# A change to a kernel

A Trainium2 kernel in raw Bass. Each change is traced through the code before it is run; then its result is given, and at the end why.

## The inputs

From the reference program:

~~~python
D_MODEL = 1024
BATCH = 1
SEQ = 512
DEPTH = 1
DEC_BATCH = 8
DEC_SEQ = 1
PAST_LEN = 2048
PAGE_SIZE = 128
F32 = jnp.float32
EPS = 1e-6
N_META = 16
N_BRANCH = 4
BRANCH_W = D_MODEL // N_BRANCH
HA = 4
DVA = BRANCH_W // HA
DQA = DVA // 2
QBLK = 128
HB = 4
DKB = BRANCH_W // HB
DVB = BRANCH_W // HB
RET_CHUNK = 128
ROPE_BASE = 10000.0
WC = BRANCH_W
HC = 4
BWC = WC // HC
CONV_W = 4
LRU_C = 8.0
HD = 4
DVD = BRANCH_W // HD
DKD = DVD // 2
GLA_RANK = 16
GLA_TAU = 16.0
GLA_CHUNK = 16
N_GROUPS = 4
EXP_PER_GROUP = 4
N_EXPERTS = N_GROUPS * EXP_PER_GROUP
TOP_K_IN = 2
D_EXPERT = 256
SPLITS = (HA * 2 * DQA, HA * 2 * DQA, HA * DVA,
          HB * DKB, HB * DKB, HB * DVB, HB * DVB,
          WC, WC,
          HD * DKD, HD * DKD, HD * DVD, HD * DVD, GLA_RANK)
IN_W = sum(SPLITS)
kernel_name = 'hybrid_diffattn_retention_rglru_gla_hmoe_step'
~~~

The reference program's inputs, by name, type and shape:

~~~text
x_prompt: float32 [1, 512, 1024]
x_sample: float32 [8, 1, 1024]
cache_k_a: float32 [1, 160, 128, 4, 64]
cache_v_a: float32 [1, 160, 128, 4, 64]
state_ret: float32 [1, 8, 4, 64, 64]
state_lru_h: float32 [1, 8, 256]
state_lru_conv: float32 [1, 8, 3, 256]
state_gla: float32 [1, 8, 4, 32, 64]
page_table: int32 [8, 16]
meta: float32 [16, 1024]
norm1: float32 [1, 1024]
w_in: float32 [1, 1024, 3088]
qn: float32 [1, 32]
kn: float32 [1, 32]
lam: float32 [1, 4, 32]
an: float32 [1, 64]
rn: float32 [1, 64]
conv_w: float32 [1, 4, 256]
conv_b: float32 [1, 256]
lru_wa: float32 [1, 4, 64, 64]
lru_ba: float32 [1, 256]
lru_wx: float32 [1, 4, 64, 64]
lru_bx: float32 [1, 256]
lru_lam: float32 [1, 256]
gla_w2: float32 [1, 16, 128]
gla_b: float32 [1, 128]
gn: float32 [1, 64]
w_branch: float32 [1, 4, 256, 1024]
w_merge: float32 [1, 1024, 4096]
b_merge: float32 [1, 4096]
w_out: float32 [1, 1024, 1024]
norm2: float32 [1, 1024]
rg_w: float32 [1, 1024, 4]
rg_b: float32 [1, 4]
re_w: float32 [1, 1024, 16]
re_b: float32 [1, 16]
ex_w1: float32 [1, 16, 1024, 256]
ex_w3: float32 [1, 16, 1024, 256]
ex_w2: float32 [1, 16, 256, 1024]
~~~

## The kernel

This version passes the check below. Parts that the changes do not touch are left out, as marked.

~~~python
from contextlib import ExitStack
import concourse.bass as bass
from concourse import mybir
F32 = mybir.dt.float32
I32 = mybir.dt.int32
ALU = mybir.AluOpType
ACT = mybir.ActivationFunctionType
X = mybir.AxisListType.X
P = 128
DM = 1024
KT = DM // P
META, SEQ, DEC = 16, 512, 8
# ... lines 13 to 15 left out
N = SEQ + DEC
HN = N // 2
NB = 5
# ... lines 19 to 22 left out
HALF = PAGES // 2
# ... lines 24 to 26 left out
NE = 16
QUADS, ROUNDS = 4, 3
CAP = 32 * ROUNDS
TILES = QUADS * ROUNDS
OVER = 10
FAR = 4096
RB = N // NB
WCH = 1280
RING = 6
# ... lines 36 to 43 left out
C_DT = C_SIN + T
# ... lines 45 to 49 left out
C_LT = C_EPS + 1
C_IO = C_LT + P
C_W = C_IO + 16
# ... lines 53 to 76 left out
BANK = {name: 2 * (i % 2) for i, name in enumerate(PROJ[:FIRST])}
# ... lines 78 to 107 left out
def program(nc, w_in, w_mg, w_dp, w_out, w_13, w_2, x_d, n2_d, xT_d, const_d, vec_d, ret0_d, gla0_d, kc, vc, pt, o):
    with ExitStack() as ctx:
        def sb(name, cols, dt=F32):
# ... lines 111 to 119 left out
        cst = sb("cst", C_W)
        vec = sb("vec", V_W)
        xn = sb("xn", KT * T)
        ring = sb("ring", RING * WCH)
# ... lines 124 to 142 left out
        gtab = ctx.enter_context(nc.sbuf_tensor("gtab", [P, 3 * (TILES + 2 * OVER)], I32))
        ps = ctx.enter_context(nc.psum_tensor("ps", [P, 8, 512], F32))
# ... lines 145 to 157 left out
        ident = cc(C_ID, P)
# ... lines 159 to 161 left out
        acc = view(qk, 0, KT, N)
# ... lines 163 to 189 left out
        sc = small[:, 136:200]
        qbc = view(sgd, 0, DEC, 256)
        S = view(sgd, 2048, DEC, SLOTS, 8)
# ... lines 193 to 211 left out
        hTr, hgT, hsq = view(tmp, 0, KT, N), view(xn, 0, KT, N), view(cst, C_DT, 4, N)
        rw32, ms32, fold32, n2c = view(g0, 0, KT, 32), view(g0, 256, 32), view(g0, 288, 32), view(g0, 320, KT)
# ... lines 214 to 217 left out
        rt = view(ea, 100, 20, NB, 4)
        f12 = view(dr, 0, 2, NB, 4, 4)
        f1, f2, sel, pos = [view(dr, 80 * i, NB, 4, 4) for i in range(4)]
        ecnt, eov, eend, edel = [view(dr, 400 + 16 * i, NE) for i in range(4)]
        ecmp, etab, ebase, thr = view(dr, 464, OVER, NE), view(dr, 624, NE), view(dr, 640, NE), view(dr, 656, 4)
        pos_f, tab_f = view(dr, 660, 10), view(dr, 670, OVER + 1)
        g_w, slots = view(dr, 880, TILES + 2 * OVER), view(dr, 912, P)
        row_f, tile_f, tokid = view(dr, 690, 10), view(dr, 700, 10), view(dr, 710, NB)
        io_row, io_tile = view(dr, 720, P), view(dr, 720 + P, TILES + OVER + 1)
        n_t = TILES + OVER
        oh_row, oh_tile = view(ring, 0, 10, P), view(ring, 10 * P, 2, NB, n_t)
        steps, marks = view(ring, 10 * (P + n_t), 10, n_t + 1), view(ring, 10 * (P + 2 * n_t + 1), 4, NB, n_t)
        from_row, to_row, to_row2 = [gtab[:, i * (n_t + OVER):(i + 1) * (n_t + OVER)] for i in range(3)]
# ... lines 231 to 240 left out
        yb = [view(cst, C_COS + i * DM, 2, 512) for i in range(ROUNDS)]
        yb3 = view(cst, C_COS, ROUNDS, DM)
# ... lines 243 to 263 left out
        kv_ld = [[sem(f"kv_ld{half}{u}") for u in range(2)] for half in range(2)]
# ... lines 265 to 269 left out
        la_z, s_dv = sem("la_z"), sem("s_dv")
        vb_ld, msk_ok = sem("vb_ld"), sem("msk_ok")
        gla_t, gla_v, g_exp, g_so_ev = sem("gla_t"), sem("gla_v"), sem("g_exp"), sem("g_so_ev")
        d_raw = sem("d_raw")
        wo, wo_free, ld_x2 = sem("wo"), sem("wo_free"), sem("ld_x2")
# ... lines 275 to 281 stand in the diff
        m_w = [sem(f"m_w{i}") for i in range(STREAM)]
        m_xe, m_yst = [sem(f"m_xe{i}") for i in range(ROUNDS)], [sem(f"m_yst{i}") for i in range(ROUNDS)]
        m_t, m_ta, m_td, m_h1, m_si, m_h = [sem(f"m_{k}") for k in ("t", "ta", "td", "h1", "si", "h")]
        m_ht, m_htev, m_y, m_ya, m_yd, m_use = [sem(f"m_{k}") for k in ("ht", "htev", "y", "ya", "yd", "use")]
        o_go, o_ld, o_st, o_sh = sem("o_go"), sem("o_ld"), sem("o_st"), sem("o_sh")
        o_pe, o_act, o_dve, o_row = sem("o_pe"), sem("o_act"), sem("o_dve"), sem("o_row")
        dch, ach, pch, outs = sem("dch"), sem("ach"), sem("pch"), sem("outs")
# ... lines 289 to 303 left out
        def fold(a, w):
            return a.rearrange("p (a b) -> p a b", a=2)
# ... lines 306 to 308 left out
        def half_of(c, h):
            s0 = c % RING * WCH + 512 * h
            return ring[:, s0:s0 + 512]
        def key_unit(x):
            j, u = x // 2, x % 2
            b, half = j // 2, j % 2
            s0, s1 = ((0, 4), (4, HALF + half))[u]
# ... lines 316 to 318 left out
        def _(sp):
# ... lines 320 to 327 left out
            def chunk(c):
# ... lines 329 to 338 left out
                sp.dma_start(ring[:, s * WCH:s * WCH + n], src).then_inc(w_ld[s], 16)
            def cache(j):
                b, half, is_v = j % 16 // 2, j % 2, j // 16
                src = vc if is_v else kc
                row = scr_v[b:b + 1, 0:256] if is_v else scr_qk[b:b + 1, 256:512]
                for u in range(2):
                    slots = range(4 * u, 4 * u + 4)
# ... lines 346 to 351 left out
                    for g, page in zip(slots, pages):
                        sp.dma_start(kvb[half][:, g, :], src[bass.ds(page, 1), :, :].rearrange("a p c -> (a p) c"))\
                          .then_inc(kv_ld[half][u], 16)
# ... lines 355 to 365 left out
            sp.dma_start(cst[:, :], const_d).then_inc(ld_c, 16)
# ... lines 367 to 410 left out
            sp.dma_start(hTr, xT_d[:, :, META:T]).then_inc(ld_x2, 16)
            sp.dma_start(n2c, n2_d.rearrange("a (k p) -> p (a k)", p=P), allow_slow_non_contiguous=True).then_inc(ld_x2, 16)
            chunks_to(c, len(CH))
            def weights(n):
                q, j = n // 12, n % 12
                four = slice(4 * q, 4 * q + 4)
                if j < KT:
                    src = w_13[four, :, j, :]
                else:
                    half, f = (j - KT) // 2, (j - KT) % 2
                    src = w_2[four, :, f, half * 512:(half + 1) * 512]
# ... lines 422 to 432 left out
            def residual(b):
                sp.wait_ge(tt_a, NB + b + 1)
                sp.dma_start(o["y"][b * RB:(b + 1) * RB, :], hres[b]).then_inc(y_out, 16)
            sp.wait_ge(br_ok, 4)
            sp.wait_ge(rs_out, 16)
# ... lines 438 to 444 stand in the diff
                sp.wait_ge(tt_a, b + 1)
                sp.dma_start(scr_x[b * RB:(b + 1) * RB, :], tk[b]).then_inc(xs_ok, 16)
            for b in range(3):
                residual(b)
# ... lines 449 to 462 left out
            with sp.If(n_over > 0):
                with sp.Fori(0, n_over) as i:
                    sp.wait_ge(o_go, i + 1)
                    e = sp.value_load(itab[0:1, bass.ds(i, 1)], min_val=0, max_val=NE - 1)
# ... lines 467 to 470 left out
        def _(pe):
            def loaded(c):
                pe.wait_ge(w_ld[c % RING], 16 * (c // RING + 1))
            def wsl(c, k, n=P):
                s = c % RING * WCH
                return ring[:, s + k * P:s + k * P + n]
# ... lines 477 to 481 left out
            def stat(name, lhsT, srcs, hw):
                bk = BANK[name]
# ... lines 484 to 567 left out
            def transposes(s):
# ... lines 569 to 575 left out
                for b in range(i + 2):
                    rows = P if b <= i else META
                    bk, c0 = wt_at(b)
# ... lines 579 to 672 left out
            for name in PROJ[AT["AK1"] + 1:AT["DA"] + 1]:
                t = AT[name]
                kind, i = name[:-1], name[-1]
# ... lines 676 to 704 left out
            def branch_tile(n, m):
                name = f"P{n}{m}"
                bk = BANK[name]
# ... lines 708 to 714 left out
            def product(j, q):
# ... lines 716 to 735 left out
                bk = {1: 0, 6: 2, 7: 1, 5: 3, 2: 0, 4: 2, 3: 3}[j]
# ... lines 737 to 750 left out
            def sample_values(j):
                b, half = j // 2, j % 2
# ... lines 753 to 755 left out
                for u in range(2):
                    pe.wait_ge(kv_ld[half][u], (80 if half and u else 64) * (DEC + b + 1))
                    for s in range(4 * u, ns if u else 4):
                        g = 32 * (s % 4)
                        mm = pe.matmul(ps[g:g + H, 4 + b % 2, 0:256], W[:, b, half * HALF + s, :], kvb[half][:, s, :],
                                       start=(half == 0 and s < 4), stop=(half == 1 and s >= ns - 4),
                                       tile_position=(0, g))
                    mm.then_inc(v_used, 1)
            def sample_sums():
                pe.wait_ge(sr_ok, DEC)
                for b in range(DEC):
                    g = 32 * (b % 4)
                    mm = pe.matmul(ps[g:g + H, 4, b // 4 * 256:(b // 4 + 1) * 256], fold4, sgrp[:, b, :], start=True, stop=True,
                                   tile_position=(0, g))
# ... lines 770 to 800 left out
            def gla_keys():
# ... lines 802 to 807 left out
                pe.transpose(ps[0:META, 7, 256:256 + P], kdm, ident).then_inc(gla_t, 1)
# ... lines 809 to 863 left out
            def slot_of(p, at):
# ... lines 865 to 871 left out
                if (p, at) == (1, 4):
                    pe.wait_ge(*s_mx)
                    pe.transpose(ps[0:64, 4, 0:P], mx, ident).then_inc(s_mxt[0], 1)
                if (p, at) == (1, 9):
                    pe.wait_ge(*s_mx1)
                    pe.matmul(ps[:, 5, 0:64], mxb, cst[0:64, C_ID:C_ID + 64], start=True, stop=True).then_inc(s_mxm[0], 1)
# ... lines 878 to 884 left out
            for q, (n, m) in enumerate(PAIRS):
                p = q + 1
                for at in range(8):
                    if (n, m) in STATS and STATS[n, m][0] == at:
                        if n == "D":
                            pe.wait_ge(d_raw, 4)
                            stat("DOS", cc(C_B32, P), [dsq[:, t, :] for t in range(2)], HN)
                        else:
                            pe.wait_ge(pj_free, EV["DOS"] + 1)
                            for t in range(2):
                                pe.wait_ge(a_raw, t + 3)
                                stat(f"AOS{t}", cc(C_B64, P), [osq[:, t, :]], HN)
# ... lines 897 to 905 left out
                branch_tile(n, m + 1)
                slot_of(p, 9)
            def out_tile(m):
                if m < 2:
# ... lines 910 to 916 stand in the diff
                        loaded(c)
                    if m == 0:
# ... lines 919 to 941 stand in the diff
                bk = (0, 2, 6)[n % 3]
                for k in range(KT):
                    mm = pe.transpose(ps[0:RB, bk + k // 4, (k % 4) * P:(k % 4 + 1) * P], src[:, k, b * RB:(b + 1) * RB], ident)
                mm.then_inc(tt_t, 1)
# ... lines 946 to 950 left out
            rows_of(hgT, 0, 0)
            pe.wait_ge(lg_a, 1)
            pe.wait_ge(lg_d, 1)
            for b in range(NB):
                mm = pe.matmul(ps[0:RB, 4, b * 32:(b + 1) * 32], lgT[:, b * RB:(b + 1) * RB], fold32, start=True, stop=True)
            mm.then_inc(lgm[0], 1)
            for b in range(1, NB):
                rows_of(hgT, b, b)
            rows_of(hTr, 0, NB)
            pe.wait_ge(sel_ok, 1)
            selm = sel[0:RB].rearrange("p b g e -> p b (g e)")
            every = cst[0:RB, C_ONE:C_ONE + P]
            rank = ps[0:RB, 4, 0:NB * NE].rearrange("p (b e) -> p b e", b=NB)
            pe.matmul(rank, cst[0:RB, C_LT:C_LT + RB], selm, start=True, stop=False)
            for b in range(NB - 1):
                pe.matmul(rank[:, b + 1:, :], every[:, 0:RB], selm[:, b:b + 1, :].to_broadcast([RB, NB - 1 - b, NE]),
                          start=False, stop=(b == NB - 2))
# ... lines 968 to 984 stand in the diff
                    pe.wait_ge(m_ta if u % 2 else m_td, (u - 3) // 2 + 1)
                if h == 0:
                    pe.wait_ge(m_xe[i % ROUNDS], 16 * (i // ROUNDS + 1))
                for k in range(4):
                    mm = pe.transpose(ps[:, 3 + u % 3, k * P:(k + 1) * P], xe[i % ROUNDS][:, (4 * h + k) * P:(4 * h + k + 1) * P], ident)
# ... lines 990 to 993 left out
            def hidden_one(i, k):
                for g in range(4):
                    rows = slice(32 * g, 32 * g + 32)
                    mm = pe.matmul(ps[rows, i % ROUNDS, :], xeT[i % (2 * ROUNDS)][:, k, rows], slot[(i // ROUNDS * 12 + k) % STREAM][:, g, :],
                                   start=(k == 0), stop=(k == KT - 1), tile_position=(0, 32 * g))
# ... lines 999 to 1040 left out
            def outputs(q, r):
                i = ROUNDS * q + r
                pe.wait_ge(m_htev, i + 1)
                for n in range(2):
                    if i:
                        pe.wait_ge(m_yd if n else m_ya, i)
                    for f in range(2):
                        w = weights(12 * q + KT + 2 * n + f)
                        for g in range(4):
                            rows = slice(32 * g, 32 * g + 32)
                            mm = pe.matmul(ps[rows, 6 + n, :], hT[r][:, f, rows], w[:, g, :], start=(f == 0), stop=(f == 1),
                                           tile_position=(0, 32 * g))
# ... lines 1053 to 1056 left out
            pe.wait_ge(tt_a, 2 * NB)
# ... lines 1058 to 1082 left out
            with pe.If(n_over > 0):
                pe.wait_ge(m_ya, TILES)
                pe.wait_ge(m_yd, TILES)
# ... lines 1086 to 1106 left out
        def _(act):
            link = Chain(act, ach)
            act.dma_start(vec[:, 0:V_BM], vec_d[:, 0:V_BM]).then_inc(ld_n, 16)
            for k in range(KT):
# ... lines 1111 to 1113 left out
                act.activation(xsq[:, k % 7, :], xraw[:, k, :], ACT.Square).then_inc(x_sq, 1)
# ... lines 1115 to 1117 left out
            act.activation(fold(rstd, HT), bank2(2, HT), ACT.Sqrt, bias=eps0, scale=1.0 / DM).then_inc(xsd, 1)
# ... lines 1119 to 1124 left out
            act.activation(sc[:, 3:5], sc[:, 1:3], ACT.Exp).then_inc(lam_e, 1)
            link(act.activation(sc[:, 24:26], vv(V_LL, 2), ACT.Abs))
            act.activation(sc[:, 26:28], sc[:, 24:26], ACT.Exp, scale=-1.0).then_inc(lam_e, 1)
# ... lines 1128 to 1135 left out
            def copy(name, dst, w, func=ACT.Copy, **kw):
                act.activation(fold(dst, w), pair(name, w), func, **kw).then_inc(pj_free, 1)
# ... lines 1138 to 1201 left out
            for name in PROJ[:AT["DA"] + 1]:
                t = AT[name]
                kind, i = name[:-1], (int(name[-1]) if name[-1].isdigit() else 0)
                beside(name, 0)
                if kind in ("AQ", "AK"):
# ... lines 1207 to 1209 left out
                    act.activation(asq[:, j, :], aqk[:, j, :], ACT.Square).then_inc(a_sq, 1)
# ... lines 1211 to 1248 left out
                elif name == "DA":
                    b = ready(name)
                    act.activation(fold(das, HT), ps[:, b:b + 2, 0:HT], ACT.Copy).then_inc(pj_free, 1)
# ... lines 1252 to 1256 left out
                elif kind == "CI":
                    copy(name, ri[:, i, :], HT, ACT.Sigmoid, bias=vv(V_BX + i))
                    if i == 1:
                        act.wait_ge(pj_free, t + 1)
                        act.wait_ge(conv_ok, 3)
                        for t2 in range(2):
                            link(act.activation(th[:, t2, :], aa[:, t2, :], ACT.Tanh, scale=sc[:, 20 + t2:21 + t2]))
                            act.activation(aa[:, t2, :], aa[:, t2, :], ACT.Exp, scale=sc[:, 20 + t2:21 + t2]).then_inc(c_act, 1)
# ... lines 1265 to 1291 left out
            def ret_means():
                for t in range(2):
                    copy(f"BMEAN{t}", bsd[:, t, :], HN)
                act.activation(fold(dg[:, 0, :], HT), pair("LA", HT), ACT.Identity, bias=vv(V_GB)).then_inc(pj_free, 1)
                for t in range(2):
                    act.wait_ge(b_cen, t + 1)
                    act.activation(bn[:, t, :], brv[:, 2 + t, :], ACT.Square).then_inc(b_sq, 1)
# ... lines 1299 to 1310 left out
            for q, (n, m) in enumerate(PAIRS):
# ... lines 1312 to 1317 left out
                act.activation(sgtv[:, 0, 0:HN], ps[:, 0, 0:HN], ACT.Copy).then_inc(g_a, 1)
# ... lines 1319 to 1343 left out
                if p == 7:
# ... lines 1345 to 1347 left out
                    for g in range(2):
                        act.activation(dsq[:, g, :], brv[:, 6 + g, :], ACT.Square).then_inc(d_raw, 1)
                if p == 11:
                    act.wait_ge(s_av, 2)
                    for t in range(2):
                        for hh_ in range(2):
                            r = slice(64 * hh_, 64 * hh_ + 64)
                            cols = ps[r, 5, :].rearrange("p (u t b h) -> p u t b h", u=2, t=2, b=4)[:, :, t, :, 2 * t + hh_]
                            ins = act.activation(brv[r, t, SEQ:N].rearrange("p (u b) -> p u b", u=2), cols, ACT.Copy)
                        ins.then_inc(a_raw, 1)
                    for t in range(2):
                        act.wait_ge(a_raw, 2)
                        act.activation(osq[:, t, :], brv[:, t, :], ACT.Square).then_inc(a_raw, 1)
                act.wait_ge(g_a, 5 * q + 5)
                for h in range(2):
                    act.wait_ge(mg_used, 2 * p - 1 + h)
                    projection(n, m + h, h)
            act.activation(sc[:, 54:55], eps, ACT.Sqrt)
# ... lines 1366 to 1374 stand in the diff
                           bias=eps[0:RB, :]).then_inc(r2, 1)
            def normed(b):
                act.wait_ge(tt_t, b + 1)
                bk = (0, 2, 6)[b % 3]
                act.activation(fold(tk[b], 512), ps[0:RB, bk:bk + 2, :], ACT.Copy, scale=sc[0:RB, 40 + b:41 + b]).then_inc(tt_a, 1)
            act.wait_ge(r1, 2)
            act.activation(rt[0:RB, 0, :, :], rt[0:RB, 0, :, :], ACT.Exp).then_inc(r2, 1)
# ... lines 1382 to 1384 left out
            act.activation(rt[0:RB, 1, :, 0:1], rt[0:RB, 1, :, 0:1], ACT.Exp).then_inc(r2, 1)
            for b in range(2, NB):
                normed(b)
            for b in range(NB):
                act.wait_ge(tt_t, NB + b + 1)
                bk = (0, 2, 6)[(NB + b) % 3]
                act.activation(fold(hres[b], 512), ps[0:RB, bk:bk + 2, :], ACT.Copy).then_inc(tt_a, 1)
# ... lines 1392 to 1398 left out
            act.wait_ge(g_ok, 1)
            def out_copy(i):
# ... lines 1401 to 1403 left out
                act.activation(yb[i % ROUNDS][:, 0, :], ps[:, 6, :], ACT.Copy, scale=g_w[:, i:i + 1]).then_inc(m_ya, 1)
# ... lines 1405 to 1420 left out
            with act.If(n_over > 0):
                act.wait_ge(m_yst[0], 32 * QUADS)
                with act.Fori(0, n_over) as i:
# ... lines 1424 to 1428 left out
                    act.activation(yb[0][:, 0, :], ps[:, 6, :], ACT.Copy, scale=g_w[:, TILES:TILES + 1]).then_inc(o_act, 1)
        @block.vector
        def _(dve):
            link = Chain(dve, dch)
            tt, ts, stt = dve.tensor_tensor, dve.tensor_scalar, dve.scalar_tensor_tensor
# ... lines 1434 to 1442 left out
            for k in range(KT):
                dve.wait_ge(ld_x[k // 2], 16)
                ts(xgv[:, k, :], xraw[:, k, :], vv(V_N1 + k), None, ALU.mult).then_inc(xg_ok, 1)
# ... lines 1446 to 1459 left out
            for k in range(KT):
                if k == 4:
                    scaled("AK0")
                stt(xnv[:, k, :], xraw[:, k, :], vv(V_N1 + k), rstd, ALU.mult, ALU.mult).then_inc(xn_ok, 1)
# ... lines 1464 to 1468 left out
            dve.tensor_reduce(sc[:, 1:3], lp, X, ALU.add).then_inc(par, 1)
# ... lines 1470 to 1485 left out
            stt(sc[:, 20:22], q, -16.0, z, ALU.mult, ALU.add).then_inc(par, 1)
# ... lines 1487 to 1493 left out
            def causal_max(s):
                h, i = head_block(s)
                n = META + P * (i + 1)
                for m in range(2):
# ... lines 1498 to 1502 left out
                    if i < 3:
                        dve.tensor_reduce(nb, main[:, 0:k], X, ALU.max, negate=True).then_inc(smx, 1)
                    else:
# ... lines 1506 to 1509 left out
                        tt(nb, sc[:, 38:39], sc[:, 39:40], ALU.min).then_inc(smx, 1)
# ... lines 1511 to 1545 left out
            def sample_scores(x):
                kb, row = key_unit(x)
                dve.wait_ge(k_mul, x + 1)
                dve.tensor_reduce(row, kb.rearrange("p s (m d) -> p s m d", d=32), X, ALU.add).then_inc(k_used, 1)
# ... lines 1550 to 1582 left out
            for r in range(10):
# ... lines 1584 to 1591 left out
                if r == 7:
# ... lines 1593 to 1595 left out
                    stt(th[:, :, :], xc[:, :, :], 1.0, th[:, :, :], ALU.add, ALU.mult).then_inc(c_q, 1)
# ... lines 1597 to 1666 left out
            def max_rows():
                dve.wait_ge(*s_mxt)
                link(dve.tensor_reduce(mx1, ps[0:64, 4, 0:P], X, ALU.max))
                ts(mxb, cst[0:64, C_ONE:C_ONE + P], mx1, None, ALU.mult).then_inc(s_mx1[0], 1)
            def minus_max():
                dve.wait_ge(*s_mxm)
                link(dve.tensor_copy(Mb.rearrange("p b m -> p (b m)"), ps[:, 5, 0:64]))
                tt(S, S, Mb.unsqueeze(2).to_broadcast([P, DEC, SLOTS, 8]), ALU.subtract).then_inc(s_sub[0], 1)
# ... lines 1675 to 1730 left out
            def adds(q, k):
                n, m = PAIRS[q]
                c11, c12, c21, c22 = [sgtv[:, i, j * HN:(j + 1) * HN] for i in range(2) for j in range(2)]
                if k == "U":
                    dve.wait_ge(pj, AT[f"X6{n}{m}"] + 1)
                    dve.wait_ge(g_a, 5 * q + 1)
                    tt(c12, ps[:, 2, 0:HN], c11, ALU.add).then_inc(g_v, 1)
                if k == "V":
# ... lines 1739 to 1741 left out
                    tt(c21, ps[:, 1, 0:HN], c12, ALU.add).then_inc(g_v, 1)
                if k == "22":
                    dve.wait_ge(pj, AT[f"X5{n}{m}"] + 1)
                    dve.wait_ge(g_v, 7 * q + 2)
                    tt(c22, ps[:, 3, 0:HN], c21, ALU.add).then_inc(g_v, 1)
                    tt(c12, ps[:, 3, 0:HN], c12, ALU.add).then_inc(g_v, 1)
                if k == "21":
                    dve.wait_ge(pj, AT[f"X2{n}{m}"] + 1)
                    tt(c11, ps[:, 0, 0:HN], c11, ALU.add).then_inc(g_v, 1)
                    dve.wait_ge(pj, AT[f"X4{n}{m}"] + 1)
                    dve.wait_ge(g_v, 7 * q + 3)
                    tt(c21, ps[:, 2, 0:HN], c21, ALU.add).then_inc(g_v, 1)
                if k == "12":
                    dve.wait_ge(pj, AT[f"X3{n}{m}"] + 1)
                    dve.wait_ge(g_v, 7 * q + 4)
                    tt(c12, ps[:, 3, 0:HN], c12, ALU.add).then_inc(g_v, 1)
# ... lines 1758 to 1860 left out
            def merge(m):
# ... lines 1862 to 1865 left out
                tt(acc[:, m, :], acc[:, m, :], p_, ALU.add).then_inc(mg_used, 1)
# ... lines 1867 to 1882 left out
            io = cst[:, C_IO:C_IO + NE]
            link(dve.tensor_tensor_scan(io_row, cc(C_ONE, P), cc(C_ONE, P), -1.0, ALU.mult, ALU.add))
            link(ts(io_tile, io_row[:, 0:TILES + OVER + 1], float(P), None, ALU.mult))
            link(ts(etab, io, 32.0, None, ALU.mult))
            link(stt(etab.rearrange("p (g e) -> p g e", g=4), io[:, 0:4].unsqueeze(2).to_broadcast([P, 4, 4]),
                     float((TILES - 4) * 32), etab.rearrange("p (g e) -> p g e", g=4), ALU.mult, ALU.add))
            link(ts(ebase, etab, -1.0, float(TILES * P - 3 * CAP), ALU.mult, ALU.add))
            link(ts(thr, io[:, 0:4], float(P), float(CAP), ALU.mult, ALU.add))
            link(dve.tensor_reduce(tokid[:, 0:1], cc(C_LT, P), X, ALU.add))
            link(ts(tokid[:, 0:1], tokid[:, 0:1], -1.0, float(P - 1), ALU.mult, ALU.add))
            for b in range(NB - 1, -1, -1):
# ... lines 1894 to 1910 stand in the diff
            dve.wait_ge(r1, 1)
            link(tt(l_, ps[R, 4, 0:NB * 32].rearrange("p (b n) -> p b n", b=NB)[:, :, 0:20],
                    rstd2.unsqueeze(2).to_broadcast([RB, NB, 20]), ALU.mult))
# ... lines 1914 to 1958 stand in the diff
            link(dve.tensor_reduce(eov, over4, X, ALU.add))
            link(dve.tensor_tensor_scan(eend, cst[:, C_ONE:C_ONE + NE], eov, 0.0, ALU.mult, ALU.add))
            link(tt(edel, eend, eov, ALU.subtract))
            link(stt(edel, edel, float(P), ebase, ALU.mult, ALU.add))
            link(ts(where, rank, 32.0, None, ALU.is_ge))
# ... lines 1964 to 1971 stand in the diff
            link(dve.tensor_reduce(pos_f[R, :], f12[R].rearrange("p n b g e -> p (n b) (g e)"), X, ALU.add))
            tt(steps[R], pos_f[R, :].unsqueeze(2).to_broadcast([RB, 10, TILES + OVER + 1]),
               io_tile[R].unsqueeze(1).to_broadcast([RB, 10, TILES + OVER + 1]), ALU.is_ge).then_inc(idx2_ok, 1)
# ... lines 1975 to 2007 stand in the diff
                  .then_inc(m_td, 1)
            def h_mult(i):
                dve.wait_ge(m_si, i + 1)
                tt(hm[i % ROUNDS], si[i % ROUNDS], ps[:, i % ROUNDS, 256:512], ALU.mult).then_inc(m_h, 1)
# ... lines 2012 to 2014 left out
            def out_copy(i):
# ... lines 2016 to 2018 left out
                ts(yb[i % ROUNDS][:, 1, :], ps[:, 7, :], g_w[:, i:i + 1], None, ALU.mult).then_inc(m_yd, 1)
# ... lines 2020 to 2037 left out
            with dve.If(n_over > 0):
                dve.wait_ge(m_yst[0], 32 * QUADS)
                with dve.Fori(0, n_over) as i:
# ... lines 2041 to 2045 left out
                    ts(yb[0][:, 1, :], ps[:, 7, :], g_w[:, TILES:TILES + 1], None, ALU.mult).then_inc(o_dve, 1)
# ... lines 2047 to 2056 left out
        def _(pool):
# ... lines 2058 to 2064 left out
            for x in range(K_UNITS):
# ... lines 2066 to 2083 left out
                b, half = j // 2, j % 2
                kb, _row = key_unit(x)
                pool.wait_ge(kv_ld[half][u], (80 if half and u else 64) * (b + 1))
                pool.tensor_tensor(kb, kb, qbc[:, b:b + 1, :].to_broadcast([P, HALF // 2 + (half and u), 256]), ALU.mult)\
                    .then_inc(k_mul, 1)
            def merge(i, n, m):
# ... lines 2090 to 2092 left out
                if i < KT:
                    pool.tensor_tensor(acc[:, m, :], g, p_, ALU.mult).then_inc(mg_used, 1)
                else:
                    link(pool.tensor_tensor(p_, g, p_, ALU.mult))
                    pool.tensor_tensor(acc[:, m, :], acc[:, m, :], p_, ALU.add).then_inc(mg_used, 1)
# ... lines 2098 to 2100 left out
            def masks():
                link(pool.memset(msk.rearrange("p l t -> p (l t)"), 0.0))
                for l, size in enumerate(LEVELS[:7]):
                    n = 64 // size
                    half = msk[:, l, :].rearrange("p (b u s) -> p b u s", u=2, s=size)[:, :, 1, :]
# ... lines 2106 to 2148 left out
            pool.wait_ge(gla_v, GV["s"])
            pool.dma_start(o["gla"], gst).then_inc(outs, 16)
            link(pool.memset(g0[:, 0:288], 0.0))
            pool.memset(ms32[:, 20:21], 1.0 / DM)
            pool.tensor_copy(rw32[:, :, 0:20], view(vec, V_RW, KT, 20)).then_inc(rw_ok, 1)
# ... lines 2154 to 2164 stand in the diff
                pool.indirect_dma_start(out=xe[i % ROUNDS], out_offset=None, in_=scr_x,
                                        in_offset=on_rows(from_row[:, i:i + 1]),
                                        bounds_check=N - 1, oob_is_err=False).then_inc(m_xe[i % ROUNDS], 16)
            def add_rows(rows, to, done):
                pool.indirect_dma_start(out=o["y"], out_offset=on_rows(to), in_=rows.rearrange("p a n -> p (a n)"), in_offset=None,
                                        bounds_check=N - 1, oob_is_err=False, compute_op=ALU.add).then_inc(done, 16)
            def first_choices(i):
                pool.wait_ge(m_ya, i + 1)
                pool.wait_ge(m_yd, i + 1)
                add_rows(yb[i % ROUNDS], to_row[:, i:i + 1], m_yst[i % ROUNDS])
            def second_choices(q):
                for r in range(ROUNDS):
                    pool.wait_ge(m_yst[r], 32 * q + 16)
                for r in range(ROUNDS):
                    i = ROUNDS * q + r
                    add_rows(yb[r], to_row2[:, i:i + 1], m_yst[r])
            pool.wait_ge(tab_ok, 1)
# ... lines 2182 to 2188 stand in the diff
                if more:
                    gather(i)
                    gather(i + 1)
                first_choices(ROUNDS * q)
                if more:
# ... lines 2194 to 2199 left out
            with pool.If(n_over > 0):
# ... lines 2201 to 2203 left out
                with pool.Fori(0, n_over) as i:
                    pool.indirect_dma_start(out=xe[0], out_offset=None, in_=scr_x,
                                            in_offset=on_rows(from_row[:, TILES:TILES + 1]),
# ... lines 2207 to 2210 left out
                    add_rows(yb[0], to_row[:, TILES:TILES + 1], o_st)
# ... lines 2212 to 2253 left out
def kernel(**inputs):
# ... lines 2255 to 2258 left out
    def cols(v):
# ... lines 2260 to 2264 left out
    aq, ak, av, bq, bk, bv, bg_, cx_, cg_, dq, dk, dv_, dr_, da = [w[:, i:j] for i, j in zip(cut[:-1], cut[1:])]
# ... lines 2266 to 2272 left out
    both = np.concatenate([wm.reshape(4, KT, P, 1024), wbt.reshape(4, KT, P, 256)], 3)
# ... lines 2274 to 2333 left out
~~~

## The check

Each version is built for the chip and then run in the instruction-level simulator with its race detector on. The run must end, and the outputs must be finite and agree with the reference within bounds. A version can fail by a data race, a semaphore race, a deadlock, NaN or inf, wrong values, a read of memory that it has not written, or a refusal by the build. The simulator fills memory that was never written with NaN and refuses most reads of bytes that still belong to an earlier tile.

## Change 1, to the kernel above

~~~diff
--- before.py
+++ after.py
@@ -275,7 +275,7 @@
         wo_rd = sem("wo_rd")
         y_out, hsq_ok, hg_ok = sem("y_out"), sem("hsq_ok"), sem("hg_ok")
         tt_t, tt_a, route_t = sem("tt_t"), sem("tt_a"), sem("route_t")
-        lgm, rank_ok, tab_t, tab_tt = [(route_t, i + 1) for i in range(4)]
+        lgm, rank_ok, tab_t, tab_tt, wts_t, wts_tt = [(route_t, i + 1) for i in range(6)]
         rw_ok, lg_t, lg_a, lg_d = sem("rw_ok"), sem("lg_t"), sem("lg_a"), sem("lg_d")
         r1, r2, sel_ok, idx_ok = sem("r1"), sem("r2"), sem("sel_ok"), sem("idx_ok")
         xs_ok, idx2_ok, oh_ok, oh2_ok, tab_ok, g_ok = [sem(k) for k in ("xs_ok", "idx2_ok", "oh_ok", "oh2_ok", "tab_ok", "g_ok")]
@@ -438,7 +438,7 @@
             sp.wait_ge(mg_used, 4 * KT)
             for n in range(8):
                 weights(n)
-            sp.wait_ge(wo, KT)
+            sp.wait_ge(wo, KT + 1)
             weights(8)
             weights(9)
             for b in range(NB):
@@ -910,7 +910,7 @@
                     pe.wait_ge(pj_free, EV[f"PA{6 + m}"] + 1)
                 else:
                     pe.wait_ge(wo_free, m - 1)
-                for k in range(KT):
+                for half, k in [(h, k) for h in range(2) for k in range(KT)] if m == KT - 1 else [(None, k) for k in range(KT)]:
                     c8 = 4 * (m // 4) + k // 2
                     c = CAT[f"WO{c8}"]
                     if k % 2 == 0:
@@ -919,23 +919,26 @@
                         pe.wait_ge(mg_used, 3 * KT + k + 1)
                     s0 = c % RING * WCH + k % 2 * 512 + m % 4 * P
                     for h in range(2):
-                        mm = pe.matmul(ps[:, 2 * (m % 2) + h, 0:HN], ring[:, s0:s0 + P], acc[:, k, h * HN:(h + 1) * HN],
-                                       start=(k == 0), stop=(k == KT - 1))
+                        if half in (None, h):
+                            mm = pe.matmul(ps[:, 2 * (m % 2) + h, 0:HN], ring[:, s0:s0 + P], acc[:, k, h * HN:(h + 1) * HN],
+                                           start=(k == 0), stop=(k == KT - 1))
                     if m == 3 and k in (1, 3):
                         mm.then_inc(wo_rd, 1)
+                    if half == 0 and k == KT - 1:
+                        mm.then_inc(wo, 1)
                 mm.then_inc(wo, 1)
             def logits(q):
                 pe.wait_ge(rw_ok, 1)
-                pe.wait_ge(hg_ok, 4 * q + 4)
-                pe.wait_ge(hsq_ok, 4 * q + 4)
                 for h in range(2):
+                    pe.wait_ge(hg_ok, 4 * q + 4 + q * h)
+                    pe.wait_ge(hsq_ok, 4 * q + 4 + q * h)
                     cols = slice(h * HN, (h + 1) * HN)
                     for square in range(2):
                         for j in range(4):
                             w, v = (ms32, hsq[:, j, cols]) if square else (rw32[:, 4 * q + j, :], hgT[:, 4 * q + j, cols])
                             mm = pe.matmul(ps[32 * j:32 * j + 32, 4 + h, 0:HN], w, v, start=(q == 0 and not square),
                                            stop=(q == 1 and square == 1), tile_position=(0, 32 * j))
-                mm.then_inc(lg_t, 1)
+                    mm.then_inc(lg_t, 1)
             def rows_of(src, b, n):
                 if n >= 3:
                     pe.wait_ge(tt_a, n - 2)
@@ -968,17 +971,24 @@
             pe.matmul(ps[:, 5, 0:NB * NE], every, selm, start=True, stop=True).then_inc(rank_ok[0], 1)
             for b in range(1, 3):
                 rows_of(hTr, b, NB + b)
-            pe.wait_ge(oh2_ok, 2)
-            pe.wait_ge(oh_ok, 2)
             for b in range(NB):
-                for j in range(4):
-                    mm = pe.matmul(ps[32 * j:32 * j + n_t, 5, 0:P], marks[0:RB, j, b, :], oh_row[0:RB, NB * (j % 2) + b, :],
+                pe.wait_ge(oh_ok, 2 * b + 3)
+                for j in range(2):
+                    mm = pe.matmul(ps[32 * j:32 * j + n_t, 5, 0:P], marks[0:RB, j, b, :], oh_row[0:RB, NB * j + b, :],
                                    start=(b == 0), stop=(b == NB - 1), tile_position=(0, 32 * j))
             mm.then_inc(tab_t[0], 1)
             pe.wait_ge(sel_ok, 2)
-            pe.transpose(ps[:, 5, P:2 * P], slots, ident).then_inc(tab_tt[0], 1)
-            for b in range(3, NB):
-                rows_of(hTr, b, NB + b)
+            pe.transpose(ps[:, 5, P:P + 64], slots[0:64], ident[0:64, 0:64]).then_inc(tab_tt[0], 1)
+            rows_of(hTr, 3, NB + 3)
+            pe.wait_ge(oh_ok, 2 * NB + 2)
+            for b in range(NB):
+                for j in range(2):
+                    mm = pe.matmul(ps[32 * j:32 * j + n_t, 4, 0:P], marks[0:RB, 2 + j, b, :], oh_row[0:RB, NB * j + b, :],
+                                   start=(b == 0), stop=(b == NB - 1), tile_position=(0, 32 * j))
+            mm.then_inc(wts_t[0], 1)
+            rows_of(hTr, 4, NB + 4)
+            pe.wait_ge(sel_ok, 3)
+            pe.transpose(ps[:, 4, P:P + 64], slots[0:64], ident[0:64, 0:64]).then_inc(wts_tt[0], 1)
             def rows_T(u):
                 i, h = u // 2, u % 2
                 if u >= 3:
@@ -1366,9 +1376,13 @@
             for m in range(KT):
                 act.wait_ge(wo_free, m + 1)
                 if m >= 4:
-                    act.wait_ge(lg_t, 1)
-                act.activation(hsq[:, m % 4, :], hTr[:, m, :], ACT.Square).then_inc(hsq_ok, 1)
-            act.wait_ge(lg_t, 2)
+                    act.wait_ge(lg_t, 2)
+                if m < KT - 1:
+                    act.activation(hsq[:, m % 4, :], hTr[:, m, :], ACT.Square).then_inc(hsq_ok, 1)
+            for h in range(2):
+                act.wait_ge(wo_free, KT + h)
+                act.activation(hsq[:, 3, h * HN:(h + 1) * HN], hTr[:, KT - 1, h * HN:(h + 1) * HN], ACT.Square).then_inc(hsq_ok, 1)
+            act.wait_ge(lg_t, 3)
             act.activation(lgT[:, 0:HN], ps[:, 4, 0:HN], ACT.Copy).then_inc(lg_a, 1)
             act.wait_ge(*lgm)
             act.activation(sc[0:RB, 45:50], ps[0:RB, 4, 0:NB * 32].rearrange("p (b n) -> p b n", b=NB)[:, :, 20], ACT.Sqrt,
@@ -1894,17 +1908,23 @@
                 link(ts(tokid[:, b:b + 1], tokid[:, 0:1], float(b * RB + 1), None, ALU.add))
             dve.wait_ge(ld_x2, 32)
             for m in range(KT):
-                dve.wait_ge(wo, m + 1)
                 bk = 2 * (m % 2)
-                tt(fold(hTr[:, m, :], HN), fold(hTr[:, m, :], HN), ps[:, bk:bk + 2, 0:HN], ALU.add).then_inc(wo_free, 1)
-                dve.wait_ge(wo_free, m + 1)
-                ts(hgT[:, m, :], hTr[:, m, :], n2c[:, m:m + 1], None, ALU.mult).then_inc(hg_ok, 1)
-            dve.wait_ge(lg_t, 2)
+                if m < KT - 1:
+                    dve.wait_ge(wo, m + 1)
+                    tt(fold(hTr[:, m, :], HN), fold(hTr[:, m, :], HN), ps[:, bk:bk + 2, 0:HN], ALU.add).then_inc(wo_free, 1)
+                    dve.wait_ge(wo_free, m + 1)
+                    ts(hgT[:, m, :], hTr[:, m, :], n2c[:, m:m + 1], None, ALU.mult).then_inc(hg_ok, 1)
+            for h in range(2):
+                cols = slice(h * HN, (h + 1) * HN)
+                dve.wait_ge(wo, KT + h)
+                tt(hTr[:, KT - 1, cols], hTr[:, KT - 1, cols], ps[:, bk + h, 0:HN], ALU.add).then_inc(wo_free, 1)
+                dve.wait_ge(wo_free, KT + h)
+                ts(hgT[:, KT - 1, cols], hTr[:, KT - 1, cols], n2c[:, KT - 1:KT], None, ALU.mult).then_inc(hg_ok, 1)
+            r_first = rt[0:RB, 17, :, :]
+            ts(r_first, cst[0:RB, C_IO:C_IO + 4].unsqueeze(1).to_broadcast([RB, NB, 4]), 0.0, None, ALU.is_gt)
+            dve.wait_ge(lg_t, 4)
             dve.tensor_copy(lgT[:, HN:N], ps[:, 5, 0:HN]).then_inc(lg_d, 1)
             R = slice(0, RB)
-            w4 = sc[R, 50:54]
-            ts(w4, cst[R, C_IO:C_IO + 4], -1.0, 4.0, ALU.mult, ALU.add)
-            w4 = w4.unsqueeze(1).to_broadcast([RB, NB, 4])
             l_, rstd2 = lg[R, :, :], sc[R, 40:45]
             dve.wait_ge(r2, 1)
             dve.reciprocal(rstd2, sc[R, 45:50]).then_inc(r1, 1)
@@ -1914,45 +1934,41 @@
             link(tt(l_, l_, vec[R, V_RB:V_RB + 20].unsqueeze(1).to_broadcast([RB, NB, 20]), ALU.add))
             r = [rt[R, i, :, :] for i in range(20)]
             one = [rt[R, i, :, 0:1] for i in range(20)]
+            def flat(a):
+                return a.rearrange("p b e -> p (b e)")
             def first_of(oh, eq, c):
-                link(tt(oh, eq, w4, ALU.mult))
-                link(dve.tensor_reduce(c, oh, X, ALU.max))
-                link(tt(oh, oh, c.to_broadcast([RB, NB, 4]), ALU.is_equal))
+                link(dve.tensor_tensor_scan(flat(c), flat(r_first), flat(eq), 0.0, ALU.mult, ALU.add))
+                link(stt(oh, c, 1.0, eq, ALU.is_equal, ALU.mult))
+            def outer(dst, e_):
+                return tt(dst[R], e_.unsqueeze(2).to_broadcast([RB, NB, 4, 4]), r[4].unsqueeze(3).to_broadcast([RB, NB, 4, 4]), ALU.mult)
             gl, le = l_[:, :, 0:4], l_[:, :, 4:20].rearrange("p b (g e) -> p b g e", g=4)
             link(dve.tensor_reduce(one[2], gl, X, ALU.max))
             tt(r[0], gl, one[2].to_broadcast([RB, NB, 4]), ALU.subtract).then_inc(r1, 1)
             link(tt(r[3], gl, one[2].to_broadcast([RB, NB, 4]), ALU.is_equal))
-            first_of(r[4], r[3], one[5])
+            first_of(r[4], r[3], r[5])
             ge = f1[R]
-            for b in range(NB):
-                ins = tt(ge[:, b, :, :], le[:, b, :, :], r[4][:, b, :].unsqueeze(2).to_broadcast([RB, 4, 4]), ALU.mult)
-            link(ins)
+            link(tt(ge, le, r[4].unsqueeze(3).to_broadcast([RB, NB, 4, 4]), ALU.mult))
             link(dve.tensor_reduce(r[7], ge.rearrange("p b g e -> p b e g"), X, ALU.add))
             link(dve.tensor_reduce(one[8], r[7], X, ALU.max))
             link(tt(r[9], r[7], one[8].to_broadcast([RB, NB, 4]), ALU.is_equal))
-            first_of(r[10], r[9], one[5])
+            first_of(r[10], r[9], r[5])
             link(stt(r[11], r[10], NEG, r[7], ALU.mult, ALU.add))
             link(dve.tensor_reduce(one[12], r[11], X, ALU.max))
             tt(one[1], one[12], one[8], ALU.subtract).then_inc(r1, 1)
             link(tt(r[13], r[11], one[12].to_broadcast([RB, NB, 4]), ALU.is_equal))
-            first_of(r[14], r[13], one[5])
-            for fx, oh in ((f1, r[10]), (f2, r[14])):
-                for b in range(NB):
-                    ins = tt(fx[R][:, b, :, :], oh[:, b, :].unsqueeze(1).to_broadcast([RB, 4, 4]),
-                             r[4][:, b, :].unsqueeze(2).to_broadcast([RB, 4, 4]), ALU.mult)
-                link(ins)
+            first_of(r[14], r[13], r[5])
+            link(tt(r[18], r[10], r[14], ALU.add))
+            outer(sel, r[18]).then_inc(sel_ok, 1)
+            outer(f1, r[10])
+            outer(f2, r[14])
             fl = [v[R].rearrange("p b g e -> p b (g e)") for v in (f1, f2, sel, pos)]
-            tt(fl[2], fl[0], fl[1], ALU.add).then_inc(sel_ok, 1)
             dve.wait_ge(r2, 3)
             link(dve.tensor_reduce(one[6], r[0], X, ALU.add))
             link(dve.reciprocal(one[6], one[6]))
             link(ts(one[15], one[1], 1.0, None, ALU.add))
-            link(dve.reciprocal(one[15], one[15]))
-            link(tt(one[15], one[15], one[6], ALU.mult))
-            link(tt(one[16], one[15], one[1], ALU.mult))
             dve.wait_ge(*rank_ok)
-            rank, where = fl[3], fl[2]
-            link(dve.tensor_copy(rank, ps[R, 4, 0:NB * NE].rearrange("p (b e) -> p b e", b=NB)))
+            rank, where = ps[R, 4, 0:NB * NE].rearrange("p (b e) -> p b e", b=NB), fl[2]
+            far_off = fl[3]
             link(dve.tensor_reduce(ecnt, ps[:, 5, 0:NB * NE].rearrange("p (b e) -> p e b", b=NB), X, ALU.add))
             over4 = ecmp.rearrange("p a b -> p (a b)")[:, 0:64].rearrange("p (e n) -> p e n", n=4)
             link(tt(over4, ecnt.unsqueeze(2).to_broadcast([P, NE, 4]), thr.unsqueeze(1).to_broadcast([P, NE, 4]), ALU.is_gt))
@@ -1964,8 +1980,8 @@
             link(stt(where, rank, 64.0, where, ALU.is_ge, ALU.add))
             link(stt(where, where, float(CAP), rank, ALU.mult, ALU.add))
             link(tt(where, where, etab[R].unsqueeze(1).to_broadcast([RB, NB, NE]), ALU.add))
-            link(stt(rank, rank, float(CAP), edel[R].unsqueeze(1).to_broadcast([RB, NB, NE]), ALU.is_ge, ALU.mult))
-            link(tt(where, where, rank, ALU.add))
+            link(stt(far_off, rank, float(CAP), edel[R].unsqueeze(1).to_broadcast([RB, NB, NE]), ALU.is_ge, ALU.mult))
+            link(tt(where, where, far_off, ALU.add))
             for n in range(2):
                 ins = tt(fl[n], fl[n], where, ALU.mult)
             link(ins)
@@ -1975,33 +1991,40 @@
             dve.wait_ge(idx2_ok, 1)
             link(dve.tensor_reduce(tile_f[R, :], steps[R, :, 1:], X, ALU.add))
             link(stt(row_f[R, :], tile_f[R, :], -float(P), pos_f[R, :], ALU.mult, ALU.add))
-            tt(oh_row[R], io_row[R].unsqueeze(1).to_broadcast([RB, 10, P]), row_f[R, :].unsqueeze(2).to_broadcast([RB, 10, P]),
-               ALU.is_equal).then_inc(oh_ok, 1)
             dve.wait_ge(oh2_ok, 1)
-            for n in range(2):
-                ins = tt(marks[R, 2 + n], oh_tile[R, n], one[15 + n].to_broadcast([RB, NB, n_t]), ALU.mult)
-            ins.then_inc(oh_ok, 1)
+            tt(marks[R, 0:2], oh_tile[R], tokid[R].unsqueeze(1).unsqueeze(3).to_broadcast([RB, 2, NB, n_t]), ALU.mult).then_inc(oh_ok, 1)
+            for b in range(NB):
+                for n in range(2):
+                    ts(oh_row[R, NB * n + b, :], io_row[R], row_f[R, NB * n + b:NB * n + b + 1], None, ALU.is_equal).then_inc(oh_ok, 1)
+            def two_kinds(kind, bk):
+                dve.wait_ge(*kind)
+                dve.tensor_copy(slots[0:64, :], ps[0:64, bk, 0:P]).then_inc(sel_ok, 1)
+            two_kinds(tab_t, 5)
+            dve.wait_ge(*tab_tt)
+            kinds = [slots[:, 64 + 32 * j:64 + 32 * j + n_t] for j in range(2)]
+            link(dve.tensor_copy(slots[:, 64:128], ps[:, 5, P:P + 64]))
+            both, far = io_row[:, 0:n_t], io_row[:, 32:32 + n_t]
+            link(tt(both, kinds[0], kinds[1], ALU.add))
+            link(ts(far, both, 0.0, float(FAR), ALU.is_equal, ALU.mult))
+            stt(from_row[:, 0:n_t], both, -1.0, far, ALU.add, ALU.add).then_inc(tab_ok, 1)
+            link(dve.reciprocal(one[15], one[15]))
+            link(tt(one[15], one[15], one[6], ALU.mult))
+            link(tt(one[16], one[15], one[1], ALU.mult))
+            tt(marks[R, 2:4], oh_tile[R], rt[R, 15:17, :, 0:1].to_broadcast([RB, 2, NB, n_t]), ALU.mult).then_inc(oh_ok, 1)
+            link(dve.tensor_copy(kinds[0][:, TILES:], both[:, TILES:]))
+            for j, out in ((0, to_row), (1, to_row2)):
+                link(ts(far, kinds[j], 0.0, float(FAR), ALU.is_equal, ALU.mult))
+                link(stt(out[:, 0:n_t], kinds[j], -1.0, far, ALU.add, ALU.add))
             link(tt(ecmp, eend.unsqueeze(1).to_broadcast([P, OVER, NE]),
                     io[:, 0:OVER].unsqueeze(2).to_broadcast([P, OVER, NE]), ALU.is_le))
             link(dve.tensor_reduce(tab_f[:, 0:OVER], ecmp, X, ALU.add))
             link(ts(tab_f[:, 0:OVER], tab_f[:, 0:OVER], float(NE - 1), None, ALU.min))
             link(dve.tensor_copy(tab_f[:, OVER:OVER + 1], eend[:, NE - 1:NE]))
             dve.tensor_copy(itab[:, :], tab_f).then_inc(idx_ok, 1)
-            dve.wait_ge(*tab_t)
-            dve.tensor_copy(slots, ps[:, 5, 0:P]).then_inc(sel_ok, 1)
-            dve.wait_ge(*tab_tt)
-            link(dve.tensor_copy(slots, ps[:, 5, P:2 * P]))
-            kinds = [slots[:, 32 * j:32 * j + n_t] for j in range(4)]
-            both, far = io_row[:, 0:n_t], io_row[:, 32:32 + n_t]
-            link(tt(both, kinds[0], kinds[1], ALU.add))
-            link(ts(far, both, 0.0, float(FAR), ALU.is_equal, ALU.mult))
-            stt(from_row[:, 0:n_t], both, -1.0, far, ALU.add, ALU.add).then_inc(tab_ok, 1)
-            tt(g_w[:, 0:n_t], kinds[2], kinds[3], ALU.add).then_inc(g_ok, 1)
-            link(dve.tensor_copy(kinds[0][:, TILES:], both[:, TILES:]))
-            for j, out in ((0, to_row), (1, to_row2)):
-                link(ts(kinds[2 + j], kinds[j], 0.0, float(FAR), ALU.is_equal, ALU.mult))
-                ins = stt(out[:, 0:n_t], kinds[j], -1.0, kinds[2 + j], ALU.add, ALU.add)
-            ins.then_inc(g_ok, 1)
+            two_kinds(wts_t, 4)
+            dve.wait_ge(*wts_tt)
+            link(dve.tensor_copy(slots[:, 64:128], ps[:, 4, P:P + 64]))
+            tt(g_w[:, 0:n_t], kinds[0], kinds[1], ALU.add).then_inc(g_ok, 1)
             def rows_copy(i):
                 dve.wait_ge(m_t, 2 * i + 2)
                 dve.tensor_copy(xeT[i % (2 * ROUNDS)][:, 4:8, :].rearrange("p k n -> p (k n)"), ps[:, 3 + (2 * i + 1) % 3, :])\
@@ -2154,11 +2177,6 @@
             pool.wait_ge(idx2_ok, 1)
             pool.tensor_tensor(oh_tile[0:RB].rearrange("p n b t -> p (n b) t"), steps[0:RB, :, 0:n_t], steps[0:RB, :, 1:], ALU.subtract)\
                 .then_inc(oh2_ok, 1)
-            pool.wait_ge(oh2_ok, 1)
-            for n in range(2):
-                ins = pool.tensor_tensor(marks[0:RB, n], oh_tile[0:RB, n], tokid[0:RB, :].unsqueeze(2).to_broadcast([RB, NB, n_t]),
-                                         ALU.mult)
-            ins.then_inc(oh2_ok, 1)
             def gather(i):
                 if i >= ROUNDS:
                     pool.wait_ge(m_t, 2 * (i - ROUNDS) + 2)
@@ -2182,7 +2200,7 @@
             pool.wait_ge(xs_ok, 16 * NB)
             for i in range(2 * ROUNDS):
                 gather(i)
-            pool.wait_ge(g_ok, 2)
+            pool.wait_ge(g_ok, 1)
             pool.wait_ge(y_out, 16 * NB)
             for q in range(QUADS):
                 i, more = ROUNDS * (q + 2), q < QUADS - 2
~~~

### Trace

1. The diff in order, no judgement yet.
- `route_t` gains values 5 and 6 (`wts_t`, `wts_tt`).
- SP waits `wo` for KT + 1.
- PE splits output tile m = 7 into halves with an extra `wo`. `logits` waits and increments per half.
- PE table matmuls: kinds 0 and 1 stay in bank 5, and kinds 2 and 3 move to bank 4. The transposes shrink to 64 rows.
- ACT squares m = 7 by halves and waits `lg_t` 2 and 3.
- DVE: m = 7 by halves, `r_first` scan selection, `outer`, rank read from PSUM, per-block `oh_row`, two-phase tables, `g_ok` only once.
- Pool: the token marks move to DVE, and the `g_ok` wait drops from 2 to 1.

2. Output tiles. For m = 0..6, `wo` reaches 7. For m = 7 the pair list runs half 0 with k = 0..7 into bank 2, and `if half == 0 and k == KT - 1` raises it to 8. Half 1 goes into bank 3 and the final increment gives 9. SP's KT + 1 is 9. DVE waits 8 then 9, and `bk` is set to 2 outside the `if`, so it reads banks 2 and 3 in turn. While it reads bank 2, PE writes bank 3, a different bank. Bank 3 was last read for m = 5, which PE's wait `wo_free` 6 covers.

3. Logit counts. `hg_ok` is 7 after m = 6, then 8 and 9; `hsq_ok` is the same. For q = 0 both halves wait 4; for q = 1 the waits are 8 and 9. `lg_t` runs 1, 2, 3, 4. ACT reuses `hsq` rows at m ≥ 4 after `lg_t` 2, when both halves of q = 0 are read. ACT reads bank 4 at 3 while PE may be on bank 5; DVE reads bank 5 at 4. These match.

4. Does the scan select the first equal entry? `r_first` is (0,1,1,1) per block. With equal flags (0,1,1,0), the scan gives 0,1,2,2; `c == 1` times the flag gives (0,1,0,0). At the next block the factor 0 resets the state. `r[5]` has 20 contiguous elements and slots 17 and 18 lie within the 20 of `rt`. `r_first` is written long before `first_of`, with linked DVE operations between. This holds.

5. Are the three-free-dimension operands legal? The outer product has steps (4,0,1) and (4,1,0). The passing `tt(S, S, Mb...)` already carries a middle zero step over three free dimensions, so the instruction form exists. `sel` equals (`r[10]` + `r[14]`) times the group flag, equal to the old sum. PE reads it after `sel_ok` 1, and DVE overwrites it as `where` only after `rank_ok`.

6. Rank in PSUM. Each `stt` has one PSUM tensor (`rank`) and one SBUF tensor, so the Trainium skill's PSUM page limit of one PSUM tensor input per VectorE instruction is kept. `far_off` writes `pos`, which nothing else holds now. Bank 4 is not written by PE again until after `oh_ok` 12, which DVE gives after these reads.

7. `oh_ok` counts. Token marks give 1. Block b then adds two, giving 3, 5, 7, 9, 11; PE waits 2b + 3, the same values. The weight marks give 12, which is 2·NB + 2. `oh2_ok` is 1 from Pool and DVE waits 1. Ring ranges: `oh_row` 0–1280, `oh_tile` 1280–1500, `steps` 1500–1730, `marks` 1730–2170; none overlap.

8. Table phase one. PE fills bank 5 partitions 0–21 and 32–53; DVE copies `ps[0:64, 5, 0:P]`. The gap partitions were written by the 32-wide logits, so no unwritten bytes are read. `sel_ok` 2 precedes the transpose `slots[0:64]` into columns 128–191; DVE waits `route_t` 4. `from_row` is then written and `tab_ok` rises. `both` and `far` overwrite `io_row`, whose last readers precede them on DVE.

9. Phase two. Bank 4 takes the weight tables and `route_t` becomes 5. DVE writes `slots[0:64]`, `sel_ok` becomes 3, PE transposes into `ps[:, 4, P:P + 64]`, and `route_t` becomes 6. DVE then runs `dve.tensor_copy(slots[:, 64:128], ps[:, 4, P:P + 64])` and the add into `g_w`. `to_row` and `to_row2` are linked before `g_ok` 1, so Pool's wait for 1 covers them.

10. Who writes bank 4 next, and is that write held until this copy ends? `rows_T(u)` writes `ps[:, 3 + u % 3, ...]`: u = 0 bank 3, u = 1 bank 4, u = 2 bank 5. The guard `if u >= 3` does not apply to u = 1, and with h = 1 it has no `m_xe` wait of its own. It inherits u = 0's wait on `m_xe[0]` ≥ 16.

11. What does `m_xe[0]` imply? Gather 0 waits `tab_ok` 1 and `xs_ok` 80, and its i < ROUNDS branch has no further wait. DVE raises `tab_ok` before the weight marks, `itab` and the bank-4 copy. Pool's `g_ok` wait comes after all six first gathers. PE's `tt_a` 2·NB comes from ACT, which waits on `tt_t` and not on DVE's copy. In the old code bank 5 was the last table bank and its read preceded `tab_ok`, so the gather chain closed it. That closure is missing for bank 4.

12. Does another PE wait help? `sel_ok` 3 covers only DVE's copy of columns 0–127, before the transpose. After `wts_tt`, the printed PE waits are `tt_a` and `m_xe`. Lines 1053–1056 and 1058–1082 are left out; no printed line shows a `g_ok` wait on PE. Even an `idx_ok` wait would come too early, since DVE raises it before `two_kinds(wts_t, 4)`. The four transposes for u = 1 cover columns 0–511 on all partitions, overlapping the 128–191 that DVE reads. The PSUM page also makes a PE write with a VectorE read of one bank and quadrant at once a collision.

13. Other phase-two neighbours: u = 2 on bank 5 stays behind `tab_ok`; bank 3 has no table. No cycle appears: `wts_t` needs DVE's marks, which need only `tab_tt` from PE, and `rows_of` n = 8 and 9 need `tt_a` 6 and 7 from ACT, which runs freely.

14. Weighing: the counts, scan and layout all close. One fault remains: PE's `rows_T(1)` write of bank 4 against DVE's final weight-table read, with no printed wait between them. The detector should report this before any value is compared. The remaining doubt is a hidden PE wait.

Verdict before the run: it fails with a data race (chance of passing: 14 in 100).

### Result

The version failed with a data race.

~~~text
PsumBankConflict: PSUM bank conflict (core 0): PE WRITE(ps) and the earlier DVE READ(ps) both use PSUM bank 4, partitions 0-31, and nothing orders them: the earlier instruction is DVE instruction #651 and engine PE is only synchronized with DVE instructions through #650.
Prior Instruction I-9931 : DVE TensorCopy wait:S[route_t]>=6 out=[dt.float32@dr_set+976:[[1072, 128], [1, 64]]] in=[dt.float32@ps_set+2176:[[4096, 128], [1, 64]]]  update:S[dch]++1
Current Instruction I-6736 :  PE Matmult out=[dt.float32@ps_set+2048:[[4096, 128], [1, 128]]] in=[dt.float32@cst_set:[[4295, 128], [1, 128]], dt.float32@cg_set+512:[[1072, 128], [1, 128]]] start_tensor_calc=True stop_tensor_calc=True is_transpose=True tile_size=(128, 128) tile_position=(0, 0) 
~~~

## Trying a fix

Steps 10 to 12 found this. PE I-6736 is `rows_T(1)`'s transpose into bank 4; DVE I-9931, #651, is the copy after `wts_tt` (`route_t` 6). PE is synchronized through #650 only. `rows_T(1)` must wait for `g_ok` 1, raised by the add linked behind that copy.

~~~diff
--- before.py
+++ after.py
@@ -992,4 +992,6 @@
             def rows_T(u):
                 i, h = u // 2, u % 2
+                if u == 1:
+                    pe.wait_ge(g_ok, 1)
                 if u >= 3:
                     pe.wait_ge(m_ta if u % 2 else m_td, (u - 3) // 2 + 1)
~~~

The add that raises `g_ok` follows the linked copy, so PE's write of bank 4 comes after the read. DVE needs nothing from PE beyond `wts_tt`, issued earlier, so no cycle appears, and no count changes. Bank 5 stays behind `tab_ok`. The remaining risk is a left-out reuse of `ring` that was guarded by the old table counts while `marks` and `oh_row` are now read later. A pass is the likelier outcome. Chance of passing: 82 in 100.

The patched version passed the check.

The pass bears out that `g_ok` 1 orders `rows_T(1)` behind the last weight-table read, and that no second fault lay behind it in the simulator; it was not run on a chip. The patch cures the fault. It holds this transpose, and the PE work behind it, until DVE's last copy from bank 4 and the add into `g_w` have ended; the bank needs only the wait for the copy, since the add touches no PSUM. The printed lines show no other place to mend: bank 5's last table read precedes `tab_ok`. The forecast's `ring` risk was a guess at left-out lines.

## Why change 1 failed

The rule, from the Trainium skill's PSUM page, is order per bank and quadrant, whatever columns are touched. Before the change the last table read, from bank 5, preceded `tab_ok`, so the gather's wait protected it. A chip could be harmed: that page gives `PSUM_COLLISION` and wrong reads, and the k = 1 transpose overwrites the read columns 128-191.

The trace in hindsight. Steps 10 and 11 decided it, and they hold. Recounted and found to hold: `oh_ok` 12, `route_t` 6, `wo` 9, and `tt_a` 6 and 7 for row tiles 8 and 9. Step 12 rested in part on left-out PE lines, and step 14 kept a doubt about a hidden wait; the failing run removed it. The patched version keeps the halves, the scan selection, the rank read from PSUM and the two table phases, so the simulator accepts them. No second fault showed.

To carry over. When a PSUM table moves to another bank, or its last read moves behind the semaphore that releases later work, find the next writer of that bank and check that its wait chain includes that last read, especially where a guard such as `u >= 3` skips the first trips.
